# Two transformer layers with attention, expert mixture, convolution and gated feed-forward

A Trainium2 kernel in Tile, and a series of changes to it. Each change is traced through the code, then its result is given.

The kernel keeps 256 tokens in SBUF as two 128-token halves and passes them through mixers, feed-forward stages and a top-2 mixture of eight experts. `Stream` brings weight blocks of [128, 2048] in by DMA into `wraw` tiles, up to three ahead in the base configuration. ScalarE then copies each block into an F32R high part `wh`, and VectorE subtracts to get the low part `wl`, so that `mm3` can form a product from three TensorE matmuls. Activations are transposed by TensorE into PSUM banks that rotate by group, and split the same way into `xTh` and `xTl`, which share the six slots of tag `b8` in `xp` with other large tiles. Semaphores come from the framework, which follows the reads and writes of each tile, so the order of events is set by data dependences, by slot releases and by the order of first writes within a tag.

## The inputs

The reference program's inputs, by name, type and shape:

~~~text
x: float32 [1, 256, 1024]
ln_g: float32 [2, 2, 1024]
ln_b: float32 [2, 2, 1024]
rel_table: float32 [32, 8]
w_in_ab: float32 [1, 1024, 3672]
w_gate_a: float32 [1, 16, 256]
b_gate_a: float32 [1, 256]
g_norm_a: float32 [1, 128]
w_out_ab: float32 [1, 1024, 1024]
w_in_cd: float32 [1, 1024, 3080]
b_forget: float32 [1, 8]
w_out_cd: float32 [1, 1024, 1024]
w1_dense: float32 [1, 1024, 2816]
w3_dense: float32 [1, 1024, 2816]
w2_dense: float32 [1, 2816, 1024]
w_router: float32 [1, 1024, 8]
w1_moe: float32 [1, 8, 1024, 3584]
w3_moe: float32 [1, 8, 1024, 3584]
w2_moe: float32 [1, 8, 3584, 1024]
mix_norm_g_2: float32 [1, 1024]
w_in_2: float32 [1, 1024, 2560]
rel_bias_2: float32 [32, 8]
conv_w_2: float32 [1, 31, 512]
conv_b_2: float32 [1, 512]
conv_ln_g_2: float32 [1, 512]
conv_ln_b_2: float32 [1, 512]
w_out_2: float32 [1, 1024, 1024]
ffn_norm_g_2: float32 [1, 1024]
w_gate_2: float32 [1, 1024, 2816]
w_up_2: float32 [1, 1024, 2816]
w_down_2: float32 [1, 2816, 1024]
final_norm_g_2: float32 [1024]
~~~

## The kernel

This version passes the check below. Parts that the changes do not touch are left out, as marked.

~~~python
import math
from contextlib import ExitStack
import numpy as np
import concourse.bass as bass
import concourse.tile as tile
from concourse import mybir
from concourse._compat import with_exitstack
F32 = mybir.dt.float32
F32R = mybir.dt.float32r
BF16 = mybir.dt.bfloat16
I32 = mybir.dt.int32
U32 = mybir.dt.uint32
AF = mybir.ActivationFunctionType
ALU = mybir.AluOpType
AX = mybir.AxisListType
P = 128
D = 1024
T = 256
NEG = -1e30
ALPHA = 4.0 ** 0.25
FF = 2816
FFE = 3584
NE = 8
R_RAW = 3
N_SPLIT = 3
AHEAD = 2
NATIVE2 = ()
class Stream:
    def __init__(self, tc, raw_pool, pool, blocks, n_raw=R_RAW, n_split=N_SPLIT, ahead=AHEAD, native=()):
        self.tc, self.nc = tc, tc.nc
        self.raw_slots = [(raw_pool, "wraw")] * n_raw
        self.split_slots = [pool] * n_split
        self.blocks, self.native = blocks, native
        self.base_ahead = ahead
        self.ready, self.raws = [], []
        self.n_raw = self.n_used = 0
        self.more_raw = self.more_split = ([], 0)
        self.first = False
    def more(self, blocks, *pools):
        self.more_raw = ([(p, t) for p, t, n in pools for _ in range(n)], self.n_used + blocks)
    def wider(self, blocks, pool, n):
        self.more_split = ([pool] * n, self.n_used + blocks)
    @staticmethod
    def _slot(base, more, i):
        slots = base + more[0] if i < more[1] else base
        return slots[i % len(slots)]
    def _load(self):
        pool, tag = self._slot(self.raw_slots, self.more_raw, self.n_raw)
        raw = pool.tile([P, 2048], F32, tag=tag, name="wraw")
        for c in self._parts(self.n_raw):
            self.nc.sync.dma_start(raw[:, c], self.blocks[self.n_raw][:, c])
        self.n_raw += 1
        self.raws.append(raw)
    def _parts(self, i):
        return [slice(0, 2048)] if i else [slice(0, 1024), slice(1024, 2048)]
    def _split(self):
        nc = self.nc
        i = self.n_used + len(self.ready)
        raw = self.raws.pop(0)
        if i in self.native:
            self.ready.append((raw, None))
            return
        pool = self._slot(self.split_slots, self.more_split, i)
        wh = pool.tile([P, 2048], F32R, tag="wh", name="wh")
        wl = pool.tile([P, 2048], F32R, tag="wl", name="wl")
        for c in self._parts(i):
            nc.scalar.activation(wh[:, c], raw[:, c], AF.Copy)
            nc.vector.tensor_tensor(wl[:, c], raw[:, c], wh[:, c].bitcast(F32), op=ALU.subtract)
        self.ready.append((wh, wl))
    def take(self):
        if self.first:
            with self.tc.high_priority():
                self._fill()
        else:
            self._fill()
        self.n_used += 1
        return self.ready.pop(0)
    def _fill(self):
        n = len(self.blocks)
        deep = len(self.raw_slots)
        if self.n_used < self.more_raw[1]:
            deep = max(deep, min(deep + len(self.more_raw[0]), self.more_raw[1] - self.n_used))
        while self.n_raw < min(self.n_used + deep, n):
            self._load()
        ahead = self.base_ahead
        if self.n_used < self.more_split[1]:
            ahead += len(self.more_split[0])
        while self.n_used + len(self.ready) < min(self.n_used + 1 + ahead, self.n_raw):
            self._split()
@with_exitstack
def tile_model(ctx, tc, io, out, upto=None):
    nc = tc.nc
    cp = ctx.enter_context(tc.tile_pool(name="cp", bufs=1))
    xp = ctx.enter_context(tc.tile_pool(name="xp", bufs=6))
    rawp = ctx.enter_context(tc.tile_pool(name="rawp", bufs=R_RAW))
    wp = ctx.enter_context(tc.tile_pool(name="wp", bufs=N_SPLIT))
    sp = ctx.enter_context(tc.tile_pool(name="sp", bufs=4))
    ps = ctx.enter_context(tc.tile_pool(name="ps", bufs=1, space=bass.MemoryType.PSUM))
    def ffn_order(w1, w3, w2, n, lag=1):
        r = []
        for j in range(n):
            r += [w1[j], w3[j]]
            if j >= lag:
                r.append(w2[j - lag])
        return r + [w2[j] for j in range(n - lag, n)]
    NF, NM = FF // 256, FFE // 256
# ... lines 107 to 111 left out
    order += moe_order
    second = len(order)
    order += [io["w_in2"][i] for i in range(10)] + [io["w_out2"][i] for i in range(4)]
    order += ffn_order(io["w1_2"], io["w3_2"], io["w2_2"], NF)
    ws = Stream(tc, rawp, wp, order, native=[second + i for i in NATIVE2])
    groups = {"acc": (0, 1, 2, 3), "mm": (4, 5, 6, 7), "lg4": (0, 1, 2, 3), "lg": (2, 3), "ppt": (4, 5), "po": (6,),
              "pj": (7,), "acc0": (0, 1), "acc1": (2, 3)}
    turns = {g: 0 for g in groups}
    def bank(group, name):
        i = groups[group][turns[group] % len(groups[group])]
        turns[group] += 1
        return ps.tile([P, 512], F32, tag="bank%d" % i, name=name)
    def mmt(name="mm"):
        return bank("mm", name)
    def mm(o, l, r, start, stop):
        nc.tensor.matmul(o, l, r, start=start, stop=stop, skip_group_check=True)
    def mm3(o, lh, ll, rh, rl, start, stop):
        mm(o, lh, rh, start, False)
        mm(o, lh, rl, False, False)
        mm(o, ll, rh, False, stop)
    def split_to(oh, ol, src):
        nc.scalar.activation(oh, src, AF.Copy)
        nc.vector.tensor_tensor(ol, src, oh.bitcast(F32), op=ALU.subtract)
    def tok(tt):
        return slice(tt * P, (tt + 1) * P)
    def half(nh):
        return slice(nh * 512, (nh + 1) * 512)
    def load_const(pool, name):
        ap = io[name]
        t = pool.tile(list(ap.shape), F32, tag=name, name=name, bufs=1)
        nc.gpsimd.dma_start(t, ap)
        return t
    def bcast(pool, ap, name):
        t = pool.tile([P, D], F32, tag=name, name=name, bufs=1)
        nc.gpsimd.dma_start(t, ap.partition_broadcast(P))
        return t
    def ln_params(pool, gi):
        return bcast(pool, io["ln_g"][gi], "lng"), bcast(pool, io["ln_b"][gi], "lnb")
    def transpose_tile(src, tt, oh, ol, full=None, group="mm"):
        for kk in range(2):
            pt = bank(group, "ptr")
            for j in range(4):
                k = kk * 4 + j
                nc.tensor.transpose(pt[:, tok(j)], src[:, tok(k)], ident)
            v = pt.rearrange("p (j t) -> p j t", j=4)
            ks = slice(kk * 4, kk * 4 + 4)
            split_to(oh[:, ks, tok(tt)], ol[:, ks, tok(tt)], v)
            if full is not None:
                nc.scalar.activation(full[:, ks, tok(tt)], v, AF.Copy)
    def new_xT():
        h = xp.tile([P, 8, T], F32R, tag="b8", name="xTh")
        l = xp.tile([P, 8, T], F32R, tag="b8", name="xTl")
        return h, l
    def new_oT():
        h = xp.tile([P, 8, T], F32R, tag="b8", name="oTh")
        l = xp.tile([P, 8, T], F32R, tag="b8", name="oTl")
        return h, l
    def take8():
        return [w if w is None else w.rearrange("p (k n) -> p k n", k=8) for w in ws.take()]
    def take2():
        return [w.rearrange("p (k n) -> p k n", k=2) for w in ws.take()]
    def proj_cols(xT, full=None, group="mm"):
        wh, wl = take8()
        o = bank(group, "pc")
        for ct in range(2):
            for k in range(8):
                oc = o[:, ct * 256:(ct + 1) * 256]
                if wl is None:
                    mm(oc, wh[:, k, tok(ct)], full[:, k, :], k == 0, k == 7)
                else:
                    mm3(oc, wh[:, k, tok(ct)], wl[:, k, tok(ct)], xT[0][:, k, :], xT[1][:, k, :], k == 0, k == 7)
        return o.rearrange("p (c t) -> p c t", c=2)
    def proj_tok(xT, n=1, group="mm"):
        w_ = [take8() for _ in range(n)]
        o_ = [bank(group, "pt") for _ in range(n)]
        for tt in range(2):
            for (wh, wl), o in zip(w_, o_):
                for k in range(8):
                    mm3(o[:, tt * 256:(tt + 1) * 256], xT[0][:, k, tok(tt)], xT[1][:, k, tok(tt)],
                        wh[:, k, :], wl[:, k, :], k == 0, k == 7)
        o_ = [o.rearrange("p (c t) -> p c t", c=2) for o in o_]
        return o_ if n > 1 else o_[0]
    def proj_small(xT, w, name):
        o = mmt("psm")
        for k in range(8):
            for i, (a, b) in enumerate(((0, 0), (0, 1), (1, 1), (1, 0))):
                mm(o[:8, :T], w[a][:, k, :], xT[b][:, k, :], k == 0 and i == 0, k == 7 and i == 3)
        s_ = sp.tile([8, T], F32, tag="psm", name="psm", bufs=1)
        nc.vector.tensor_copy(s_, o[:8, :T])
        r = mmt(name)[:, :16].rearrange("p (t h) -> p t h", t=2)
        for tt in range(2):
            nc.tensor.transpose(r[:, tt, :], s_[:, tok(tt)], ident[:8, :8])
        return r
    def out_mms(acc, oT, w, k0, tt, first, last):
        for kk in range(2):
            for nh in range(2):
                mm3(acc[nh], oT[0][:, k0 + kk, tok(tt)], oT[1][:, k0 + kk, tok(tt)],
                    w[0][:, kk, half(nh)], w[1][:, kk, half(nh)], first and kk == 0, last and kk == 1)
    def new_acc(t):
        return [bank("acc%d" % t, "acc%d" % nh) for nh in range(2)]
    def rstd_of(var, eps, scale=1.0, n=1):
        v = sp.tile([P, n], F32, tag="rs_a%d" % n, name="rs_a")
        nc.gpsimd.tensor_scalar(v, var, scale, eps, op0=ALU.mult, op1=ALU.add)
        r = sp.tile([P, n], F32, tag="rs_b%d" % n, name="rs_b")
        nc.gpsimd.tensor_tensor(r, v, mhalf[:, :n], op=ALU.pow)
        return r
    def residual_ln(pool, x, acc, params, xn, tt, xT):
        with tc.high_priority():
            _residual_ln(pool, x, acc, params, xn, tt, xT)
    def _residual_ln(pool, x, acc, params, xn, tt, xT):
        g, b = params
        r = pool.tile([P, D], F32, tag="r", name="r", bufs=2)
        s2 = sp.tile([P, 2], F32, tag="s2", name="s2")
# ... lines 225 to 227 left out
        nmu = sp.tile([P, 1], F32, tag="nmu", name="nmu")
        nc.vector.scalar_tensor_tensor(nmu, s2[:, 0:1], s2[:, 1:2], mrow, op0=ALU.add, op1=ALU.mult)
        ss = sp.tile([P, 1], F32, tag="ss", name="ss")
        nc.scalar.activation(xn[:, tt], r, AF.Square, bias=nmu, scale=1.0, accum_out=ss)
        rs = rstd_of(ss, 1e-5, 1.0 / D)
        for nh in range(2):
            c = half(nh)
            nc.vector.scalar_tensor_tensor(r[:, c], r[:, c], nmu, g[:, c], op0=ALU.add, op1=ALU.mult)
            nc.vector.scalar_tensor_tensor(xn[:, tt, c], r[:, c], rs, b[:, c], op0=ALU.mult, op1=ALU.add)
        transpose_tile(xn[:, tt], tt, *xT, group="acc%d" % tt)
    def rms_tile(pool, h, g, o):
        ss = sp.tile([P, 1], F32, tag="ss", name="ss")
        nc.scalar.activation(o, h, AF.Square, accum_out=ss)
        rs = rstd_of(ss, 1e-6, 1.0 / D)
        nc.vector.scalar_tensor_tensor(o, h, rs, g, op0=ALU.mult, op1=ALU.mult)
    def ffn(fp, fr, fw, xT, n, finish):
        accs = [new_acc(0), new_acc(1)]
        ws.more(3 * n, (fr, "wraw", 4))
        ws.wider(3 * n, fw, 1)
        ws.first = False
        def silu(h1):
            s1 = fp.tile([P, 2, 256], F32, tag="s1", name="s1")
            nc.scalar.activation(s1, h1, AF.Silu)
            return s1
        def gate(s1, h3):
            a = fp.tile([P, 2, 256], F32, tag="a", name="a")
            nc.vector.tensor_tensor(a, s1, h3, op=ALU.mult)
            return a
        def turn(a):
            pt = mmt("pa")
            for ft in range(2):
                for tt in range(2):
                    nc.tensor.transpose(pt[:, tok(ft * 2 + tt)], a[:, tt, tok(ft)], ident)
            ah = fp.tile([P, 2, T], F32R, tag="ah", name="ah")
            al = fp.tile([P, 2, T], F32R, tag="al", name="al")
            split_to(ah, al, pt.rearrange("p (f t) -> p f t", f=2))
            return ah, al
        h1, h3 = proj_tok(xT, 2)
        a = gate(silu(h1), h3)
        for j in range(1, n):
            s1 = silu(proj_tok(xT))
            aT = turn(a)
            a = gate(s1, proj_tok(xT))
            w = take2()
            if j < n - 1:
                for tt in range(2):
                    out_mms(accs[tt], aT, w, 0, tt, j == 1, False)
        w1 = take2()
        out_mms(accs[0], aT, w, 0, 0, False, False)
        aT1 = turn(a)
        out_mms(accs[0], aT1, w1, 0, 0, False, True)
        finish(0, accs[0])
        out_mms(accs[1], aT, w, 0, 1, False, False)
        out_mms(accs[1], aT1, w1, 0, 1, False, True)
        finish(1, accs[1])
    def make_rows(mk, oh, table, which):
        pb = mmt("pb")
        mm(pb[:8, :384], tabs[:, table, :], oh, True, True)
        sb = mk([8, 384], "sb")
        nc.vector.tensor_copy(sb, pb[:8, :384])
        scr = tc.dram_tile([8, 384], F32, name="scr%d" % which)
        nc.gpsimd.dma_start(scr, sb)
        rows = tc.dram_tile([P, 3072], F32, name="rows%d" % which)
        nc.gpsimd.dma_start(rows, scr.rearrange("h m -> (h m)").partition_broadcast(P))
        return rows
    def load_strip(pool, rows):
        st = pool.tile([P, 8, 256], F32, tag="strip", name="strip")
        src = bass.AP(tensor=rows.tensor, offset=rows.offset + 127, ap=[[3071, P], [384, 8], [1, 256]])
        nc.gpsimd.dma_start(st, src)
        return st
    def attention(mk, mkT, qT, kT, v, strip, extra, oT, k0, lg="lg", on_act=False):
        zs = {}
        def scores(tt, q):
            S = P * (tt + 1)
            lgs = [bank(lg, "lg").rearrange("p (i s) -> p i s", i=2) for _ in range(2)]
            for i in range(2):
                hp = 2 * q + i
                for j in range(2):
                    r = slice(j * 64, j * 64 + 64)
                    mm(lgs[j][:, i, :S], qT[r, hp, tok(tt)], kT[r, hp, :S], True, extra is None)
                if extra:
                    for j in range(2):
                        l, r = extra(hp * 2 + j, tt)
                        mm(lgs[j][:, i, :S], l, r, False, True)
            zs[tt, q] = []
            for j in range(2):
                z = mk([P, 2, 256], "z")
                mx = sp.tile([P, 2], F32, tag="mx", name="mx")
                nm = sp.tile([P, 2], F32, tag="nm", name="nm")
                sm = sp.tile([P, 2], F32, tag="sm", name="sm")
                rs = sp.tile([P, 2], F32, tag="rsm", name="rsm")
                for i in range(2):
                    h = (2 * q + i) * 2 + j
                    nc.vector.tensor_tensor_reduce(z[:, i, :S], lgs[j][:, i, :S], strip(h)[:, 256 - S:], 1.0, -3e38,
                                                   op0=ALU.add, op1=ALU.max, accum_out=mx[:, i:i + 1])
                nc.vector.tensor_scalar(nm, mx, -1.0, None, op0=ALU.mult)
                for i in range(2):
                    nc.scalar.activation(z[:, i, :S], z[:, i, :S], AF.Exp, bias=nm[:, i:i + 1], scale=1.0,
                                         accum_out=sm[:, i:i + 1])
                nc.vector.reciprocal(rs, sm)
                for i in range(2):
                    if on_act:
                        nc.scalar.activation(z[:, i, :S], z[:, i, :S], AF.Copy, scale=rs[:, i:i + 1])
                    else:
                        nc.vector.tensor_scalar(z[:, i, :S], z[:, i, :S], rs[:, i:i + 1], None, op0=ALU.mult)
                zs[tt, q].append(z)
        def values(tt, q):
            pTs = []
            for z in zs.pop((tt, q)):
                pt = bank("ppt", "ppt")
                for i in range(2):
                    for st in range(tt + 1):
                        nc.tensor.transpose(pt[:, tok(i * (tt + 1) + st)], z[:, i, tok(st)], ident)
                pT = mkT([P, 4 * P], "pT")
                n = 2 * (tt + 1) * P
                nc.scalar.activation(pT[:, :n], pt[:, :n], AF.Copy)
                pTs.append(pT)
            po = bank("po", "po")[:, :T].rearrange("p (i t) -> p i t", i=2)
            for i in range(2):
                for st in range(tt + 1):
                    for j in range(2):
                        h = (2 * q + i) * 2 + j
                        mm(po[j * 64:(j + 1) * 64, i, :], v[:, st, h * 64:(h + 1) * 64],
                           pTs[j][:, tok(i * (tt + 1) + st)], st == 0, st == tt)
            c = slice(k0 + 2 * q, k0 + 2 * q + 2)
            split_to(oT[0][:, c, tok(tt)], oT[1][:, c, tok(tt)], po)
        return scores, values
    STEPS = ((0, 0), (0, 1), (1, 0), (1, 1))
    class Mix:
        def __init__(self, oT, finish):
            self.oT, self.finish = oT, finish
            self.w, self.acc = [], [None, None]
        def part(self, tt, i):
            if i == 0:
                self.acc[tt] = new_acc(tt)
            if i == len(self.w):
                self.w.append(take2())
            out_mms(self.acc[tt], self.oT, self.w[i], 2 * i, tt, i == 0, i == 3)
            if i == 3:
                self.finish(tt, self.acc[tt])
# ... lines 368 to 383 left out
    def stop(name, t):
        if upto == name:
            for tt in range(2):
                nc.sync.dma_start(out[tok(tt), :], t[:, tt, :])
            return True
        return False
    x = xp.tile([P, 2, D], F32, tag="b8", name="x0")
    ident = cp.tile([P, P], F32, tag="ident", name="ident")
# ... lines 392 to 395 left out
    mhalf = cp.tile([P, 4], F32, tag="mhalf", name="mhalf")
    nc.gpsimd.memset(mhalf, -0.5)
    mrow = cp.tile([P, 1], F32, tag="mrow", name="mrow")
# ... lines 399 to 405 left out
    nident = cp.tile([P, P], BF16, tag="nident", name="nident")
    nc.vector.tensor_scalar(nident, ident, NEG, None, op0=ALU.mult)
    with tc.tile_pool(name="l0", bufs=1) as lp:
        def t2(shape, name):
            return lp.tile(shape, F32, tag="t2", name=name, bufs=4)
        oT = new_oT()
        sel = lp.tile([P, 2, 256], BF16, tag="sel", name="sel")
        qT = lp.tile([P, 4, T], F32, tag="qT", name="qT")
        kT = lp.tile([P, 4, T], F32, tag="kT", name="kT")
        vb = lp.tile([P, 2, 512], F32, tag="vb", name="vb")
        with tc.tile_pool(name="gla", bufs=1) as gp:
            def g2(shape, name):
                return gp.tile(shape, F32, tag="g2", name=name, bufs=4)
# ... lines 419 to 421 left out
            gnorm = gp.tile([P, P], F32, tag="gnorm", name="gnorm")
# ... lines 423 to 427 left out
            kiT = gp.tile([P, T], F32, tag="kiT", name="kiT")
            nc.scalar.activation(kiT, misc[:, 0, :], AF.Copy)
            gw = gp.tile([P, T], F32, tag="gw", name="gw")
# ... lines 431 to 433 left out
            qiT = gp.tile([P, 4, T], F32, tag="qiT", name="qiT")
# ... lines 435 to 437 left out
            wi = gp.tile([P, 2, 8], F32, tag="wi", name="wi")
# ... lines 439 to 444 left out
            for tt in range(2):
                S = P * (tt + 1)
                sc = gp.tile([P, 256], F32, tag="sc", name="sc", bufs=2)
# ... lines 448 to 463 left out
                for r in range(8):
                    m8 = sp.tile([P, 8], F32, tag="m8", name="m8")
# ... lines 466 to 478 left out
            va = gp.tile([P, 2, 512], F32, tag="va", name="va")
            for i in range(2):
                nc.scalar.activation(va[:, :, i * 256:(i + 1) * 256], proj_tok(xT), AF.Copy)
            sg = gp.tile([P, 2, 512], F32, tag="sg", name="sg")
# ... lines 483 to 487 left out
            for tt in range(2):
                QK = gp.tile([P, 2, 7, P], F32, tag="QK", name="QK")
                QX = gp.tile([P, 2, P], F32, tag="QX", name="QX", bufs=2)
                E2 = gp.tile([P, 2, 8, P], F32, tag="E2", name="E2")
# ... lines 492 to 538 left out
            for tt in range(2):
# ... lines 540 to 545 left out
                ss = sp.tile([P, 4], F32, tag="ssg", name="ssg")
# ... lines 547 to 561 left out
        with tc.tile_pool(name="t0", bufs=1) as tp, tc.tile_pool(name="t0w", bufs=2) as wo:
            lnp = ln_params(tp, 0)
            oh = tp.tile([33, 2, 384], F32, tag="oh", name="oh")
            nc.gpsimd.dma_start(oh, io["c_oh"][:, 1:3, :])
            ws.wider(6, wo, 2)
            xn = xp.tile([P, 2, D], F32, tag="b8", name="xn")
            xT2 = new_xT()
            scores, values = attention(t2, lambda sh, n: tp.tile(sh, F32, tag="r", name=n, bufs=2), qT, kT, vb,
# ... lines 570 to 579 left out
            scores(1, 1)
            ws.first = False
            mix.part(0, 2)
            values(1, 0)
# ... lines 584 to 588 left out
            x = xn
            rows += [make_rows(t2, oh[:, i, :], i, i + 1) for i in range(2)]
    if stop("l0mix", x):
        return
    with tc.tile_pool(name="f0", bufs=2) as fp, tc.tile_pool(name="f0r", bufs=4) as fr, tc.tile_pool(name="f0w", bufs=1) as fw:
        lnp = ln_params(fp, 1)
        xn = xp.tile([P, 2, D], F32, tag="b8", name="xn")
# ... lines 596 to 600 left out
    with tc.tile_pool(name="l1", bufs=1) as lp:
        def t2(shape, name):
            return lp.tile(shape, F32, tag="t2", name=name, bufs=6)
        strip = load_strip(lp, rows[1])
        oT = new_oT()
        ws.first = True
        with tc.tile_pool(name="fox", bufs=1) as gp:
            cF = load_const(gp, "c_F")
            bf = gp.tile([P, 8], F32, tag="bf", name="bf")
# ... lines 610 to 612 left out
            wfh = gp.tile([P, 8, 8], F32R, tag="wfh", name="wfh")
            wfl = gp.tile([P, 8, 8], F32R, tag="wfl", name="wfl")
            split_to(wfh, wfl, wfr)
            R16 = gp.tile([16, 256], F32, tag="R16", name="R16")
            L16 = gp.tile([16, 8, 256], F32, tag="L16", name="L16")
            def forget():
                pf = proj_small(xT, (wfh, wfl), "pf")
                fb = gp.tile([P, 2, 8], F32, tag="fb", name="fb")
                nc.vector.tensor_tensor(fb, pf, bf[:, None, :].to_broadcast([P, 2, 8]), op=ALU.add)
                L = gp.tile([P, 2, 2, 16], F32, tag="L", name="L")
                nc.gpsimd.memset(L, 0.0)
                neg_log_sigmoid(lambda sh, n: gp.tile(sh, F32, tag=n, name=n), L[:, :, 0, 0:8], fb, [P, 2, 8])
                nc.vector.tensor_scalar(L[:, :, 1, 8:16], L[:, :, 0, 0:8], -1.0, None, op0=ALU.mult)
                for s, o in ((0, None), (1, None)):
# ... lines 627 to 629 left out
                    if s == 0:
                        nc.vector.tensor_scalar(R16, pF[:16, :256], c16[:, 0:1], None, op0=ALU.add)
                    else:
                        for h in range(8):
                            nc.vector.tensor_scalar(L16[:, h, :], pF[:16, :256], c16[:, 1:2], c16[:, 2 + h:3 + h],
                                                    op0=ALU.add, op1=ALU.mult)
            qT = gp.tile([P, 4, T], F32, tag="qT", name="qT")
            kT = gp.tile([P, 4, T], F32, tag="kT", name="kT")
            v = gp.tile([P, 2, 512], F32, tag="v", name="v")
            qT2 = lp.tile([P, 4, T], F32, tag="qT", name="qT2")
            kT2 = lp.tile([P, 4, T], F32, tag="kT", name="kT2")
            v2 = lp.tile([P, 2, 512], F32, tag="v", name="v2")
            def cols(t, i, scale, group="mm"):
                nc.scalar.activation(t[:, 2 * i:2 * i + 2, :], proj_cols(xT, group=group), AF.Copy, scale=scale)
            for i, o in enumerate(proj_tok(xT, 2)):
                nc.scalar.activation(v[:, :, i * 256:(i + 1) * 256], o, AF.Copy)
            for i, o in enumerate(proj_tok(xT, 2)):
                nc.scalar.activation(v2[:, :, i * 256:(i + 1) * 256], o, AF.Copy)
            forget()
            for i in range(2):
# ... lines 650 to 662 left out
        with tc.tile_pool(name="t1", bufs=1) as tp, tc.tile_pool(name="t1w", bufs=2) as wo:
            lnp = ln_params(tp, 2)
            ws.wider(4, wo, 2)
            xn = xp.tile([P, 2, D], F32, tag="b8", name="xn")
            xT = new_xT()
            scores, values = attention(t2, t2, qT2, kT2, v2, lambda h: strip[:, h, :], None, oT, 4)
            mix = Mix(oT, lambda tt, acc: residual_ln(tp, x, acc, lnp, xn, tt, xT))
            scores(0, 0)
            mix.part(0, 0)
            scores(0, 1)
            values(0, 0)
            mix.part(0, 1)
            scores(1, 0)
            values(0, 1)
            ws.first = False
            mix.part(0, 2)
            scores(1, 1)
# ... lines 680 to 687 left out
    with tc.tile_pool(name="moe", bufs=1) as mp, tc.tile_pool(name="moe2", bufs=2) as m2, ExitStack() as mctx:
# ... lines 689 to 691 left out
        wrh = mp.tile([P, 8, 8], F32R, tag="wrh", name="wrh")
        wrl = mp.tile([P, 8, 8], F32R, tag="wrl", name="wrl")
        split_to(wrh, wrl, wrr)
        pr = proj_small(xT, (wrh, wrl), "pr")
        lgt = mp.tile([P, 2, 8], F32, tag="lgt", name="lgt")
        sel = mp.tile([P, 2, 8], F32, tag="msel", name="msel")
        comb = mp.tile([P, 2, 8], F32, tag="comb", name="comb")
        for tt in range(2):
            nc.vector.tensor_copy(lgt[:, tt, :], pr[:, tt, :])
            m8 = sp.tile([P, 8], F32, tag="m8", name="m8")
            nc.vector.max(m8, lgt[:, tt, :])
            t8 = sp.tile([P, 8], F32, tag="t8", name="t8")
            nc.gpsimd.memset(t8, 3e38)
            nc.vector.tensor_copy(t8[:, 0:2], m8[:, 0:2])
            wk = sp.tile([P, 8], F32, tag="wk", name="wk")
            nc.vector.match_replace(wk, t8, lgt[:, tt, :], -3e38)
            nc.vector.tensor_scalar(sel[:, tt, :], wk, -3e38, None, op0=ALU.is_equal)
            nm = sp.tile([P, 1], F32, tag="nm1", name="nm1")
            nc.vector.tensor_scalar(nm, m8[:, 0:1], -1.0, None, op0=ALU.mult)
            ex = sp.tile([P, 8], F32, tag="ex8", name="ex8")
            nc.scalar.activation(ex, lgt[:, tt, :], AF.Exp, bias=nm, scale=1.0)
            dn = sp.tile([P, 1], F32, tag="dn", name="dn")
            nc.vector.tensor_tensor(ex, ex, sel[:, tt, :], op=ALU.mult)
            nc.vector.tensor_reduce(dn, ex, axis=AX.X, op=ALU.add)
            rd = sp.tile([P, 1], F32, tag="rd", name="rd")
# ... lines 717 to 722 left out
        pos = mp.tile([P, 2, 8], F32, tag="pos", name="pos")
        off = mp.tile([P, 2, 8], F32, tag="off", name="off")
        nc.vector.tensor_scalar(off, sel, -1e4, 1e4, op0=ALU.mult, op1=ALU.add)
        nc.vector.tensor_tensor(pos, pq, off, op=ALU.add)
        xh = xp.tile([P, 2, D], F32R, tag="b8", name="xh")
        xl_ = xp.tile([P, 2, D], F32R, tag="b8", name="xl")
        y = xp.tile([P, 2, D], F32, tag="b8", name="y")
        for tt in range(2):
            split_to(xh[:, tt], xl_[:, tt], x[:, tt])
            nc.scalar.activation(y[:, tt], x[:, tt], AF.Copy, scale=ALPHA)
        def gather(e, base):
            Pm = m2.tile([P, 2, P], F32R, tag="Pm", name="Pm")
            for tt in range(2):
                nc.vector.tensor_scalar(Pm[:, tt, :], iota[:, base:base + P], pos[:, tt, e:e + 1], None, op0=ALU.is_equal)
            xg = m2.tile([P, D], F32, tag="xg", name="xg", bufs=1)
            for nh in range(2):
                pgx = mmt("pgx")
                for tt in range(2):
                    mm(pgx, Pm[:, tt, :], xh[:, tt, half(nh)], tt == 0, False)
                    mm(pgx, Pm[:, tt, :], xl_[:, tt, half(nh)], False, tt == 1)
                nc.scalar.activation(xg[:, half(nh)], pgx, AF.Copy)
            eT = (m2.tile([P, 8, P], F32R, tag="eTh", name="eTh"), m2.tile([P, 8, P], F32R, tag="eTl", name="eTl"))
            for kk in range(2):
                pgt = mmt("pgt")
                for j in range(4):
                    nc.tensor.transpose(pgt[:, tok(j)], xg[:, tok(kk * 4 + j)], ident)
                ks = slice(kk * 4, kk * 4 + 4)
                split_to(eT[0][:, ks, :], eT[1][:, ks, :], pgt.rearrange("p (j t) -> p j t", j=4))
            ppt = mmt("ppm")
            for tt in range(2):
                nc.tensor.transpose(ppt[:, tok(tt)], Pm.bitcast(F32)[:, tt, :], ident)
            PT = m2.tile([P, 2, P], F32R, tag="PT", name="PT")
            nc.vector.tensor_copy(PT, ppt[:, :T].rearrange("p (t s) -> p t s", t=2))
            return eT, PT
        def scatter(e, PT, acc):
            oh_ = m2.tile([P, 2, 512], F32R, tag="oeh", name="oeh", bufs=1)
            ol_ = m2.tile([P, 2, 512], F32R, tag="oel", name="oel", bufs=1)
            for nh in range(2):
                split_to(oh_[:, nh], ol_[:, nh], acc[nh])
            for tt in range(2):
                for nh in range(2):
                    py = mmt("py")
                    mm(py, PT[:, tt, :], oh_[:, nh], True, False)
                    mm(py, PT[:, tt, :], ol_[:, nh], False, True)
                    nc.vector.scalar_tensor_tensor(y[:, tt, half(nh)], py, comb[:, tt, e:e + 1], y[:, tt, half(nh)],
                                                   op0=ALU.mult, op1=ALU.add)
        def experts(st, base):
            eTs, accs_ = {0: gather(0, base)}, {}
            def down(e, j, aT):
                if j == 0:
                    accs_[e] = new_acc(e % 2)
                wh, wl = [w.rearrange("p (k n) -> p k n", k=2) for w in st.take()]
                for kk in range(2):
                    for nh in range(2):
                        mm3(accs_[e][nh], aT[0][:, kk, :], aT[1][:, kk, :], wh[:, kk, half(nh)], wl[:, kk, half(nh)],
                            j == 0 and kk == 0, j == NM - 1 and kk == 1)
                if j == NM - 1:
                    with tc.high_priority():
                        scatter(e, eTs.pop(e)[1], accs_.pop(e))
            def turn(a):
                pt = mmt("mpt")
                for ft in range(2):
                    nc.tensor.transpose(pt[:, tok(ft)], a[:, tok(ft)], ident)
                ah = m2.tile([P, 2, P], F32R, tag="mah", name="mah")
                al = m2.tile([P, 2, P], F32R, tag="mal", name="mal")
                split_to(ah, al, pt[:, :256].rearrange("p (f t) -> p f t", f=2))
                return ah, al
            gated, turned = None, None
            for e in range(NE):
                for j in range(NM):
                    eT, _ = eTs[e]
                    hh = mmt("hh")
                    nxt = None
                    for w in range(2):
                        wh, wl = [w_.rearrange("p (k n) -> p k n", k=8) for w_ in st.take()]
                        for k in range(8):
                            mm3(hh[:, w * 256:(w + 1) * 256], eT[0][:, k, :], eT[1][:, k, :], wh[:, k, :], wl[:, k, :],
                                k == 0, k == 7)
                        if w == 0 and gated is not None:
                            nxt = (gated[0], gated[1], turn(gated[2]))
                    s1 = m2.tile([P, 256], F32, tag="ms1", name="ms1")
                    nc.scalar.activation(s1, hh[:, :256], AF.Silu)
                    a = m2.tile([P, 256], F32, tag="ma", name="ma")
                    nc.vector.tensor_tensor(a, s1, hh[:, 256:], op=ALU.mult)
                    if turned is not None:
                        down(*turned)
                    if j == NM - 4 and e + 1 < NE:
                        eTs[e + 1] = gather(e + 1, base)
                    gated, turned = (e, j, a), nxt
            nxt = (gated[0], gated[1], turn(gated[2]))
            down(*turned)
            down(*nxt)
# ... lines 815 to 817 left out
        cnt = mp.tile([P, 1], F32, tag="cnt", name="cnt")
        nc.vector.tensor_reduce(cnt, pc, axis=AX.X, op=ALU.max)
        cnti = mp.tile([P, 1], I32, tag="cnti", name="cnti")
        nc.vector.tensor_copy(cnti, cnt)
        with tc.tile_pool(name="moer", bufs=4) as mr:
            ws.first = False
            ws.more(3 * NE * NM, (mr, "wraw", 4), (xp, "b8", 3))
            experts(ws, 0)
        lnpool = mctx.enter_context(tc.tile_pool(name="lnm", bufs=1))
        lnp = ln_params(lnpool, 3)
        mixg = bcast(lnpool, io["mix_g"], "mixg")
        rv = nc.values_load(cnti[0:1, 0:1], min_val=0, max_val=256)
        with tc.If(rv > P):
            with tc.tile_pool(name="over", bufs=1) as op:
                experts(Stream(tc, op, op, moe_order, 1, 1, 0), P)
        x = xp.tile([P, 2, D], F32, tag="b8", name="x4")
        xT = new_xT()
        xTf = xp.tile([P, 8, T], F32, tag="b8", name="xTf") if NATIVE2 else None
        g, b = lnp
        with tc.tile_pool(name="rms1", bufs=2) as tp:
            with tc.high_priority():
                for tt in range(2):
                    st = sp.tile([P, 2, 6], F32, tag="bnst", name="bnst")
                    for nh in range(2):
                        nc.vector.bn_stats(st[:, nh, :], y[:, tt, half(nh)])
                    mv = sp.tile([P, 2], F32, tag="bnmv", name="bnmv")
                    nc.vector.bn_aggr(mv, st)
                    rs = rstd_of(mv[:, 1:2], 1e-5)
                    nc.vector.scalar_tensor_tensor(y[:, tt], y[:, tt], mv[:, 0:1], g, op0=ALU.subtract, op1=ALU.mult)
                    nc.vector.scalar_tensor_tensor(x[:, tt], y[:, tt], rs, b, op0=ALU.mult, op1=ALU.add)
                    if upto != "l1":
                        u = tp.tile([P, D], F32, tag="u", name="u")
                        rms_tile(tp, x[:, tt], mixg, u)
                        transpose_tile(u, tt, *xT, full=xTf)
    if stop("l1", x):
        return
    with tc.tile_pool(name="s1", bufs=1) as lp:
        def t2(shape, name):
            return lp.tile(shape, F32, tag="t2", name=name, bufs=6)
# ... lines 857 to 859 left out
        c512 = lp.tile([P, P], F32, tag="c512", name="c512")
        nc.gpsimd.memset(c512, 1.0 / 512.0)
        ones = lp.tile([P, P], F32, tag="ones", name="ones")
        nc.gpsimd.memset(ones, 1.0)
        oT = new_oT()
        ug = lp.tile([P, 4, 30 + T], F32, tag="ug", name="ug")
        nc.gpsimd.memset(ug[:, :, 0:30], 0.0)
        ga = lp.tile([P, 4, T], F32, tag="ga", name="ga")
        cv = lp.tile([P, 4, T], F32, tag="cv", name="cv")
        ws.first = True
        for ct in range(4):
            o = proj_cols(xT, xTf)
            nc.scalar.activation(ga[:, ct, :], o[:, 0, :], AF.Sigmoid)
            nc.vector.tensor_tensor(ug[:, ct, 30:], ga[:, ct, :], o[:, 1, :], op=ALU.mult)
        qT = lp.tile([P, 4, T], F32, tag="qT", name="qT")
        kT = lp.tile([P, 4, T], F32, tag="kT", name="kT")
        for i in range(2):
            nc.scalar.activation(qT[:, 2 * i:2 * i + 2, :], proj_cols(xT, xTf), AF.Copy, scale=0.125)
        for i in range(2):
            nc.scalar.activation(kT[:, 2 * i:2 * i + 2, :], proj_cols(xT, xTf), AF.Copy)
        v = lp.tile([P, 2, 512], F32, tag="v", name="v")
        scores, values = attention(t2, t2, qT, kT, v, lambda h: strip[:, h, :], None, oT, 0, on_act=True)
        def conv(ct):
            nc.scalar.activation(cv[:, ct, :], ug[:, ct, 0:T], AF.Identity, bias=cpar[:, 0, ct:ct + 1], scale=cw[:, ct, 0:1])
            for j in range(1, 31):
                nc.vector.scalar_tensor_tensor(cv[:, ct, :], ug[:, ct, j:j + T], cw[:, ct, j:j + 1], cv[:, ct, :],
                                               op0=ALU.mult, op1=ALU.add)
        for i, step in enumerate(STEPS):
            conv(i)
            scores(*step)
            if i < 2:
                nc.scalar.activation(v[:, :, i * 256:(i + 1) * 256], proj_tok(xT, group="pj"), AF.Copy)
            if i:
                values(*STEPS[i - 1])
        with tc.tile_pool(name="t2", bufs=1) as tp, tc.tile_pool(name="t2w", bufs=1) as wo:
            ffng = bcast(tp, io["ffn_g"], "ffng")
            ws.wider(4, wo, 1)
            xn = xp.tile([P, 2, D], F32, tag="b8", name="h1")
            xT = new_xT()
            def finish(tt, acc):
                for nh in range(2):
                    nc.vector.tensor_tensor(xn[:, tt, half(nh)], x[:, tt, half(nh)], acc[nh], op=ALU.add)
                u = tp.tile([P, D], F32, tag="u", name="u", bufs=2)
                rms_tile(tp, xn[:, tt], ffng, u)
                transpose_tile(u, tt, *xT, group="acc%d" % tt)
            mix = Mix(oT, finish)
            pmu = bank("pj", "pmu")
            for ct in range(4):
                mm(pmu[:, :T], c512, cv[:, ct, :], ct == 0, ct == 3)
            nc.vector.tensor_tensor(cv, cv, pmu[:, None, :T].to_broadcast([P, 4, T]), op=ALU.subtract)
            nc.scalar.activation(ga, cv, AF.Square)
            values(*STEPS[3])
# ... lines 912 to 916 left out
            vr = sp.tile([P, 2], F32, tag="vr", name="vr")
            nc.vector.tensor_copy(vr, pvr[:, 0:2])
            rs = rstd_of(vr, 1e-5, n=2)
            mix.part(0, 1)
            dg = lp.tile([P, 2, P], F32, tag="dg", name="dg")
            prs = bank("pj", "prs")
            for tt in range(2):
                nc.vector.tensor_scalar(dg[:, tt, :], ident, rs[:, tt:tt + 1], None, op0=ALU.mult)
                mm(prs[:, tok(tt)], ones, dg[:, tt, :], True, True)
            nc.vector.tensor_tensor(cv, cv, prs[:, None, :T].to_broadcast([P, 4, T]), op=ALU.mult)
            for ct in range(4):
                nc.scalar.activation(cv[:, ct, :], cv[:, ct, :], AF.Silu, bias=cpar[:, 2, ct:ct + 1],
                                     scale=cpar[:, 1, ct:ct + 1])
                split_to(oT[0][:, 4 + ct, :], oT[1][:, 4 + ct, :], cv[:, ct, :])
            ws.first = False
            for part in ((1, 0), (1, 1), (0, 2), (0, 3), (1, 2), (1, 3)):
                mix.part(*part)
# ... lines 934 to 936 left out
    with tc.tile_pool(name="f2", bufs=2) as fp, tc.tile_pool(name="f2r", bufs=4) as fr, tc.tile_pool(name="f2w", bufs=1) as fw:
        fing = bcast(fp, io["fin_g"], "fing")
        def last(tt, acc):
            r = fp.tile([P, D], F32, tag="r", name="r")
            for nh in range(2):
                nc.vector.tensor_tensor(r[:, half(nh)], x[:, tt, half(nh)], acc[nh], op=ALU.add)
            o = fp.tile([P, D], F32, tag="o", name="o", bufs=1)
            rms_tile(fp, r, fing, o)
            nc.sync.dma_start(out[tok(tt), :], o)
        ffn(fp, fr, fw, xT, NF, last)
def _buckets(max_dist, dist):
    f = np.float32
    d = np.maximum(dist, 1).astype(f)
    large = 16 + (np.log(d / f(16)) / f(math.log(max_dist / 16)) * f(16)).astype(np.int32)
    large = np.minimum(large, 31)
    return np.where(dist < 16, np.maximum(dist, 0), large)
def _constants():
# ... lines 954 to 960 left out
    E = np.zeros((P, 9, P), f)
    M = np.zeros((P, 8, P), f)
# ... lines 963 to 984 left out
    F = np.zeros((P, 384), f)
# ... lines 986 to 1001 left out
def _kn(w):
    n = w.shape[1] // 256
    return np.ascontiguousarray(w.reshape(8, P, n, 256).transpose(2, 1, 0, 3)).reshape(n, P, 2048)
def _k2(w):
    n = w.shape[0] // 256
    return np.ascontiguousarray(w.reshape(n, 2, P, 1024).transpose(0, 2, 1, 3)).reshape(n, P, 2048)
# ... lines 1008 to 1050 left out
def build(arrays, upto=None):
    import concourse.bacc as _bacc
    nc = _bacc.Bacc("TRN2", target_bir_lowering=False, num_devices=1)
    io = {n: nc.dram_tensor("in_" + n + "_dram", a.shape, mybir.dt.from_np(a.dtype), kind="ExternalInput").ap()
          for n, a in arrays.items()}
    out = nc.dram_tensor("out_0_dram", (T, D), F32, kind="ExternalOutput").ap()
    with tile.TileContext(nc) as tc:
        tile_model(tc, io, out, upto)
    return nc
def kernel(**inputs):
    from concourse.bass_utils import run_bass_kernel_spmd as _run
    arrays = _layout(inputs)
    nc = build(arrays)
    r = _run(nc, [{"in_" + n + "_dram": a for n, a in arrays.items()}], core_ids=[0])
    return r.results[0]["out_0_dram"].reshape(1, T, D)
~~~

## The check

Each version is built for the chip and then run in the instruction-level simulator with its race detector on. The run must end, and the outputs must be finite and agree with the reference within bounds. A version can fail by a data race (a PSUM bank conflict among them), a semaphore race, a deadlock, NaN or inf, wrong values, a read of memory that it has not written, or a refusal by the build. The simulator fills memory that was never written with NaN and refuses most reads of bytes that still belong to an earlier tile. Tile gives a tile its slot at its first write; tiles of one tag take their slots in the order in which the code first writes them, while other ready work may be reordered; a deadlock over slots is found when the kernel is built.

## Change 1, to the kernel above

This one passes the check and is taken as given; a later change starts from it.

~~~diff
--- before.py
+++ after.py
@@ -239,7 +239,7 @@
         ss = sp.tile([P, 1], F32, tag="ss", name="ss")
         nc.scalar.activation(o, h, AF.Square, accum_out=ss)
         rs = rstd_of(ss, 1e-6, 1.0 / D)
-        nc.vector.scalar_tensor_tensor(o, h, rs, g, op0=ALU.mult, op1=ALU.mult)
+        return nc.vector.scalar_tensor_tensor(o, h, rs, g, op0=ALU.mult, op1=ALU.mult)
     def ffn(fp, fr, fw, xT, n, finish):
         accs = [new_acc(0), new_acc(1)]
         ws.more(3 * n, (fr, "wraw", 4))
~~~

## Change 2, on top of change 1

~~~diff
--- before.py
+++ after.py
@@ -36,6 +36,8 @@
         self.n_raw = self.n_used = 0
         self.more_raw = self.more_split = ([], 0)
         self.first = False
+        self.limit = len(blocks)
+        self.after = []
     def more(self, blocks, *pools):
         self.more_raw = ([(p, t) for p, t, n in pools for _ in range(n)], self.n_used + blocks)
     def wider(self, blocks, pool, n):
@@ -63,10 +65,21 @@
         pool = self._slot(self.split_slots, self.more_split, i)
         wh = pool.tile([P, 2048], F32R, tag="wh", name="wh")
         wl = pool.tile([P, 2048], F32R, tag="wl", name="wl")
-        for c in self._parts(i):
-            nc.scalar.activation(wh[:, c], raw[:, c], AF.Copy)
-            nc.vector.tensor_tensor(wl[:, c], raw[:, c], wh[:, c].bitcast(F32), op=ALU.subtract)
+        with ExitStack() as queued:
+            for ins in self.after:
+                queued.enter_context(self.tc.issue_after(ins.ins))
+            for c in self._parts(i):
+                nc.scalar.activation(wh[:, c], raw[:, c], AF.Copy)
+                nc.vector.tensor_tensor(wl[:, c], raw[:, c], wh[:, c].bitcast(F32), op=ALU.subtract)
         self.ready.append((wh, wl))
+    def hold(self, n=0):
+        self.limit = self.n_used + n
+    def resume(self, after=(), n=None):
+        self.after = after
+        if n is not None:
+            self.hold(n)
+            self._fill()
+        self.limit = self.n_used + n if n is not None else len(self.blocks)
     def take(self):
         if self.first:
             with self.tc.high_priority():
@@ -85,7 +98,7 @@
         ahead = self.base_ahead
         if self.n_used < self.more_split[1]:
             ahead += len(self.more_split[0])
-        while self.n_used + len(self.ready) < min(self.n_used + 1 + ahead, self.n_raw):
+        while self.n_used + len(self.ready) < min(self.n_used + 1 + ahead, self.n_raw, self.limit):
             self._split()
 @with_exitstack
 def tile_model(ctx, tc, io, out, upto=None):
@@ -131,7 +144,7 @@
         mm(o, ll, rh, False, stop)
     def split_to(oh, ol, src):
         nc.scalar.activation(oh, src, AF.Copy)
-        nc.vector.tensor_tensor(ol, src, oh.bitcast(F32), op=ALU.subtract)
+        return nc.vector.tensor_tensor(ol, src, oh.bitcast(F32), op=ALU.subtract)
     def tok(tt):
         return slice(tt * P, (tt + 1) * P)
     def half(nh):
@@ -668,6 +681,7 @@
             scores, values = attention(t2, t2, qT2, kT2, v2, lambda h: strip[:, h, :], None, oT, 4)
             mix = Mix(oT, lambda tt, acc: residual_ln(tp, x, acc, lnp, xn, tt, xT))
             scores(0, 0)
+            ws.hold(4)
             mix.part(0, 0)
             scores(0, 1)
             values(0, 0)
@@ -728,8 +742,9 @@
         xl_ = xp.tile([P, 2, D], F32R, tag="b8", name="xl")
         y = xp.tile([P, 2, D], F32, tag="b8", name="y")
         for tt in range(2):
-            split_to(xh[:, tt], xl_[:, tt], x[:, tt])
+            done = split_to(xh[:, tt], xl_[:, tt], x[:, tt])
             nc.scalar.activation(y[:, tt], x[:, tt], AF.Copy, scale=ALPHA)
+        ws.resume([done], 1)
         def gather(e, base):
             Pm = m2.tile([P, 2, P], F32R, tag="Pm", name="Pm")
             for tt in range(2):
@@ -822,6 +837,8 @@
         with tc.tile_pool(name="moer", bufs=4) as mr:
             ws.first = False
             ws.more(3 * NE * NM, (mr, "wraw", 4), (xp, "b8", 3))
+            ws.resume()
+            ws.limit = second
             experts(ws, 0)
         lnpool = mctx.enter_context(tc.tile_pool(name="lnm", bufs=1))
         lnp = ln_params(lnpool, 3)
@@ -847,7 +864,10 @@
                     nc.vector.scalar_tensor_tensor(x[:, tt], y[:, tt], rs, b, op0=ALU.mult, op1=ALU.add)
                     if upto != "l1":
                         u = tp.tile([P, D], F32, tag="u", name="u")
-                        rms_tile(tp, x[:, tt], mixg, u)
+                        done = rms_tile(tp, x[:, tt], mixg, u)
+                        if tt == 0:
+                            ws.resume([done])
+                            ws._fill()
                         transpose_tile(u, tt, *xT, full=xTf)
     if stop("l1", x):
         return
~~~

Stream gains a limit and an after list, so weight splits can be held and later queued behind chosen VectorE instructions. Two things are to be checked: whether every take() finds a block in ready under the limits set by hold, resume and second, and whether the issue_after edges form no cycle with the slot waits on wh, wl and wraw.

Let N be `n_used` when `ws.hold(4)` sets the limit to N+4. `Mix.part` calls `take2()` once per new `i`, 0 to 3, so the mixer takes N to N+3, all below the limit. `ws.resume([done], 1)` then permits one split, block N+4. Before `experts(ws, 0)` the limit becomes `second`, and its 3·8·14 = 336 takes end at index `second` − 1. In the norm loop `ws.resume([done])` restores `len(self.blocks)`. Raws reach `n_used` + 3, so every `ready.pop(0)` finds a block.

Both `done` handles are VectorE instructions, so the edges bind only the subtracts into `wl`. The first `done` writes `xl_` and reads nothing of block N+4; the second writes `u` and reads nothing of blocks from `second` on. At the later `_fill()`, blocks `second` to `second`+2 need three `wh`/`wl` slots, whose last readers are expert matmuls already traced, and three `wraw` slots, which `R_RAW` provides. These edges and slot waits all point back to earlier code, so no circle closes.

Verdict: it passes the check.

Result: the version passed the check.

## Change 3, on top of change 2

~~~diff
--- before.py
+++ after.py
@@ -24,7 +24,7 @@
 R_RAW = 3
 N_SPLIT = 3
 AHEAD = 2
-NATIVE2 = ()
+NATIVE2 = (0,1)
 class Stream:
     def __init__(self, tc, raw_pool, pool, blocks, n_raw=R_RAW, n_split=N_SPLIT, ahead=AHEAD, native=()):
         self.tc, self.nc = tc, tc.nc
@@ -865,9 +865,9 @@
                     if upto != "l1":
                         u = tp.tile([P, D], F32, tag="u", name="u")
                         done = rms_tile(tp, x[:, tt], mixg, u)
-                        if tt == 0:
-                            ws.resume([done])
-                            ws._fill()
+                    if tt == 0:
+                        ws.resume([done])
+                        ws._fill()
                         transpose_tile(u, tt, *xT, full=xTf)
     if stop("l1", x):
         return
~~~

NATIVE2 becomes (0,1), so two w_in2 blocks skip the split, and the resume block in the final norm loop is re-indented. Two things are to be checked: whether transpose_tile fills both token halves of xT and xTf before proj_cols reads them, and whether raw tiles kept in ready for native blocks release their wraw slots without deadlock.

`if tt == 0:` moves out one level while `transpose_tile(u, tt, *xT, full=xTf)` keeps its depth, so the call becomes the third statement of that branch and runs for `tt` = 0 alone. It writes `full[:, ks, tok(tt)]`, columns 0 to 127 of every `k`; columns 128 to 255 of `xTf` have no writer. Its `b8` slot was held before by `xh`, `xl_` or a raw weight tile.

Block 0 of `w_in2` is native, so `wl` is None and `proj_cols` issues `mm(oc, wh[:, k, tok(ct)], full[:, k, :], k == 0, k == 7)` over all 256 columns. That read of `xTf` meets bytes of an earlier tile. `xTh` and `xTl` lack the same half, which split blocks 2 and 3 would read. A chip would use stale values for 128 tokens.

The raw slots hold: raws 0 to 2 fill three `wraw` slots, and raw 3 is loaded in the take of block 1, after block 0's matmuls are traced. The kernel breaks on the unwritten half.

Verdict: it reads memory that it has not written, or goes out of bounds.

Result: the version read memory that it had not written, or went out of bounds.

~~~text
RuntimeError: Attempt to read data for sbuf tensor xTf_26319 (id: 3619) accessed memory that's potentially conflicting with
  - xl_5130 (line 742, id: 585)
~~~

## Change 4, on top of change 2

~~~diff
--- before.py
+++ after.py
@@ -681,7 +681,6 @@
             scores, values = attention(t2, t2, qT2, kT2, v2, lambda h: strip[:, h, :], None, oT, 4)
             mix = Mix(oT, lambda tt, acc: residual_ln(tp, x, acc, lnp, xn, tt, xT))
             scores(0, 0)
-            ws.hold(4)
             mix.part(0, 0)
             scores(0, 1)
             values(0, 0)
~~~

The ws.hold(4) call before the first mix.part of the second mixer is removed, so splits there run ahead without a limit. Two things are to be checked: whether early expert splits get their wh and wl slots without a circular wait, and whether ws.resume([done], 1) leaves ready and limit consistent when blocks are already split.

Let N be `n_used` at `ws.wider(4, wo, 2)`; the mixer takes N to N+3. Raws reach `n_used` + 3, so the take at N+2 splits block N+4 and the take at N+3 splits N+5. `_slot` adds `wo` only for `i < more[1]` = N+4, so both expert blocks go to `wp`, which outlives the mixer. They are first written after N to N+3 in their tags, so no mixer weight queues behind them. They wait at most for matmuls over blocks up to N+3, and those need activations and weights up to N+3, never N+4 or N+5. Ready work that the code writes later may run while they wait, so the wait has no way back to itself.

At `ws.resume([done], 1)`, `n_used` is N+4 and `ready` holds two blocks. `hold(1)` makes the limit N+5; `_fill()` loads raw N+6, and the split loop tests N+6 < N+5 and stops. The limit bounds only that loop and removes nothing. The next index, `n_used + len(ready)` = N+6, matches the head of `raws`. Then `ws.resume()` clears `after`, the limit becomes `second`, and the first expert take pops N+4.

Verdict: it passes the check.

Result: the version passed the check.

## Change 5, on top of change 2

~~~diff
--- before.py
+++ after.py
@@ -24,7 +24,7 @@
 R_RAW = 3
 N_SPLIT = 3
 AHEAD = 2
-NATIVE2 = ()
+NATIVE2 = (0,4,5,6,7)
 class Stream:
     def __init__(self, tc, raw_pool, pool, blocks, n_raw=R_RAW, n_split=N_SPLIT, ahead=AHEAD, native=()):
         self.tc, self.nc = tc, tc.nc
@@ -865,9 +865,9 @@
                     if upto != "l1":
                         u = tp.tile([P, D], F32, tag="u", name="u")
                         done = rms_tile(tp, x[:, tt], mixg, u)
-                        if tt == 0:
-                            ws.resume([done])
-                            ws._fill()
+                    if tt == 0:
+                        ws.resume([done])
+                        ws._fill()
                         transpose_tile(u, tt, *xT, full=xTf)
     if stop("l1", x):
         return
~~~

NATIVE2 becomes (0,4,5,6,7), so five w_in2 blocks are multiplied unsplit in F32, and the resume block in the final norm loop is re-indented. Two things are to be checked: whether the b8 slots of xp suffice once xTf is allocated, and whether transpose_tile runs for each tt so that xT and xTf are wholly written before proj_cols.

`xp` has six `b8` slots. In the norm loop `y`, `x4`, `xTh`, `xTl` and `xTf` are live, which is five. `y` is last read when `x` is formed, so `oTh` and `oTl` bring the count to six. `h1` and the next `xT` pair are first written in `finish`, after the projections, when the three old transposed tiles are free. The slots suffice.

`transpose_tile(u, tt, *xT, full=xTf)` keeps its indentation under an `if tt == 0:` that moved out, so it belongs to that branch. `tt` = 1 computes `u` and never transposes it. `split_to(oh[:, ks, tok(tt)], ...)` therefore writes columns 0 to 127 of `xTh`, and 128 to 255 still belong to the slot's former tile.

Block 1 is split, so `proj_cols` calls `mm3` with `xT[0][:, k, :]`, all 256 columns of `xTh`, and that read is refused. Native block 0 reads `xTf`, which lacks the same half; the two blocks fill separate banks with no dependence between them, and either read is illegal. A chip would multiply stale data.

Verdict: it reads memory that it has not written, or goes out of bounds.

Result: the version read memory that it had not written, or went out of bounds.

~~~text
RuntimeError: Attempt to read data for sbuf tensor xTh_26317 (id: 3617) accessed memory that's potentially conflicting with
  - wraw_15295 (line 51, id: 2047)
~~~
